# A change to a kernel

A Trainium2 kernel in raw Bass. Each change is traced through the code before it is run; then its result is given, and at the end why.

## The inputs

From the reference program:

~~~python
D_MODEL = 1024
BATCH = 1
SEQ = 128
DEPTH = 2
DEC_BATCH = 1
DEC_SEQ = 256
PAST_LEN = 128
GRID_W = 64
N_MIXERS = 2
N_CONV_LAYERS = (DEPTH + 1) // 2
N_DN_LAYERS = DEPTH // 2
D_FF = 2816
CONV_WIDTH = 31
DN_HEADS = 8
DN_DK = 128
DN_DV = 128
DN_QK = DN_HEADS * DN_DK
DN_VD = DN_HEADS * DN_DV
DN_PROJ = 2 * DN_QK + 2 * DN_VD + 4 * DN_HEADS
DN_SHORT_CONV = 3
DN_CHUNK = 64
N_MOD = 9
DEEPNORM_ALPHA = (2.0 * DEPTH) ** 0.25
DEEPNORM_BETA = (8.0 * DEPTH) ** -0.25
LN_EPS = 1e-5
kernel_name = "hybrid_conv_deltanet_flow_step"
_drawn_inputs = setup_inputs
def setup_inputs(seed: int = 0) -> dict:
    key = jax.random.key(seed)
    ks = jax.random.split(key, 32)
    f32 = jnp.float32
    nrm = lambda i, shape, s: jax.random.normal(ks[i], shape, f32) * s
    d = D_MODEL
    dt = jnp.exp(jax.random.uniform(ks[24], (N_DN_LAYERS, 2, DN_HEADS), f32, np.log(1e-3), np.log(1e-1)))
    return {
        "x_prompt": nrm(0, (BATCH, SEQ, d), 1.0),
        "x_sample": nrm(1, (DEC_BATCH, DEC_SEQ, d), 1.0),
        "state_delta": nrm(2, (DEC_BATCH, N_DN_LAYERS, 2, DN_HEADS, DN_DK, DN_DV), 0.3),
        "c": nrm(3, (DEC_BATCH, d), 1.0),
        "c_ctx": nrm(4, (d,), 1.0),
        "w_mod": nrm(5, (DEPTH, d, N_MOD * d), 0.5 * d ** -0.5),
        "b_mod": nrm(6, (DEPTH, N_MOD * d), 0.02),
        "ln_g": 1.0 + nrm(7, (DEPTH, 3, d), 0.02),
        "ln_b": nrm(8, (DEPTH, 3, d), 0.02),
        "ffn_w_in": nrm(9, (DEPTH, 2, d, 2 * D_FF), d ** -0.5),
        "ffn_w_out": nrm(10, (DEPTH, 2, D_FF, d), DEEPNORM_BETA * D_FF ** -0.5),
        "cv_w1": nrm(11, (N_CONV_LAYERS, d, 2 * d), d ** -0.5),
        "cv_b1": nrm(12, (N_CONV_LAYERS, 2 * d), 0.02),
        "cv_dw": nrm(13, (N_CONV_LAYERS, CONV_WIDTH, d), CONV_WIDTH ** -0.5),
        "cv_dwb": nrm(14, (N_CONV_LAYERS, d), 0.02),
        "cv_ln_g": 1.0 + nrm(15, (N_CONV_LAYERS, d), 0.02),
        "cv_ln_b": nrm(16, (N_CONV_LAYERS, d), 0.02),
        "cv_w2": nrm(17, (N_CONV_LAYERS, d, d), DEEPNORM_BETA * d ** -0.5),
        "cv_b2": nrm(18, (N_CONV_LAYERS, d), 0.02),
        "dn_w_in": nrm(19, (N_DN_LAYERS, d, DN_PROJ), d ** -0.5),
        "dn_conv": nrm(20, (N_DN_LAYERS, DN_SHORT_CONV, 2 * DN_QK + DN_VD), DN_SHORT_CONV ** -0.5),
        "dn_a_log": jnp.log(jax.random.uniform(ks[21], (N_DN_LAYERS, 2, DN_HEADS), f32, 1.0, 16.0)),
        "dn_dt_bias": jnp.log(jnp.expm1(dt)),
        "dn_norm_g": 1.0 + nrm(22, (N_DN_LAYERS, DN_DV), 0.02),
        "dn_w_out": nrm(23, (N_DN_LAYERS, DN_VD, d), DEEPNORM_BETA * DN_VD ** -0.5),
    }
def setup_inputs(seed=0):
    import zlib
    import numpy as np
    out = dict(_drawn_inputs(seed))
    spreads = {}
    factors = {'cv_b1': 8.0,
     'cv_dwb': 8.0,
     'cv_ln_g': 31.196,
     'cv_ln_b': 30.938,
     'cv_b2': 8.0,
     'dn_norm_g': 58.929}
    for name, (base, spread) in spreads.items():
        noise = np.random.default_rng([zlib.crc32(name.encode()), seed]).standard_normal(out[name].shape)
        drawn = base * np.exp(spread * noise) if base else spread * noise
        out[name] = __import__('jax').numpy.asarray(drawn.astype(out[name].dtype))
    for name, factor in factors.items():
        out[name] = (out[name] * factor).astype(out[name].dtype)
    return out
~~~

## The kernel

This version passes the check below. Parts that the changes do not touch are left out, as marked.

~~~python
import numpy as np
import concourse.bass as bass
from concourse import mybir
F32 = mybir.dt.float32
F32R = mybir.dt.float32r
ACT = mybir.ActivationFunctionType
ALU = mybir.AluOpType
ds = bass.ds
P = 128
D = 1024
KC = D // P
DEPTH = 2
DFF = 2816
FC = DFF // P
TP, TS = 128, 256
T = TP + TS
NT = T // P
GW = 64
TAPS = 31
H = 8
ALPHA = (2.0 * DEPTH) ** 0.25
LN_EPS = 1e-5
GROUPS = ((0, 0, TP), (1, TP, T))
RING = 4
DN_BLOCKS = 32
UNITS = (2 * FC + 3 * KC, 2 * KC + KC, 2 * FC + 3 * KC, 2 * FC + 3 * KC, DN_BLOCKS + KC, 2 * FC + 3 * KC)
UNIT0 = tuple(sum(UNITS[:s]) for s in range(6))
FFN_THIRDS = ((0, 8), (8, 15), (15, 22))
COL_BMOD = (0, P)
COL_LNG, COL_LNB = 72, P + 72
COL_DW = 2 * P
# ... lines 32 to 34 left out
MOD_FIRST = 2
MOD_BESIDE_IN = {0: 5, 2: 5}
MOD_BESIDE_OUT = {0: 2, 2: 2, 3: 2}
MOD_COLS = 32
MW = D // 4
def program(nc, x_prompt, x_sample, state_delta, c, c_ctx, w_mod, b_mod, ln_g, ln_b, ffn_w_in, ffn_w_out,
# ... lines 41 to 45 left out
    with ctx:
        def sb(name, shape, dt=F32, where=ctx):
# ... lines 48 to 54 stand in the diff
        h_full = sb("h_full", [P, 4, T])
        w_raw = sb("w_raw", [P, RING, 8, P])
        w_hi = sb("w_hi", [P, RING, 8, P], F32R)
        w_lo = sb("w_lo", [P, RING, 8, P], F32R)
        mod = sb("mod", [P, DEPTH * 72, 2])
        scale1 = sb("scale1", [P, KC, 2])
        h_scale = sb("h_scale", [P, KC, 2])
        h_shift = sb("h_shift", [P, KC, 2])
        gate = sb("gate", [P, KC, 2])
        params = sb("params", [P, 5 * P])
        cond = sb("cond", [P, KC, MOD_COLS])
        ident = sb("ident", [P, P])
# ... lines 67 to 73 stand in the diff
        with ExitStack() as region:
# ... lines 75 to 100 left out
            conv = sb("conv", [P, KC, T], F32, region)
# ... lines 102 to 134 left out
            carrier = sb("carrier", [P, 14], F32, region)
# ... lines 136 to 142 stand in the diff
        inv = h_full[:, 0:2, :].rearrange("p d (t c) -> p d t c", c=P)
        inv_t = h_full[:, 2:4, :].rearrange("p d (t c) -> p d t c", c=P)
        SCAN = ((0, 1, 2), (0, 2, 1))
        LEVELS = 7
        def every_other(ap, n, side):
            if len(ap.shape) == 2:
                return ap.rearrange("p (a s c) -> p a s c", s=2, c=1 << n)[:, :, side]
# ... lines 150 to 155 stand in the diff
            return bank[2 + d] if k != 1 else bank[d]
# ... lines 157 to 160 left out
        table_out = sem("table_out")
# ... lines 162 to 164 left out
        w_lo_ready = sem("w_lo_ready")
        unit_used = sem("unit_used")
        mod_in = [sem(f"mod_in{n}") for n in range(4)]
        mod_used = sem("mod_used")
        mod_copied = sem("mod_copied")
# ... lines 170 to 173 left out
        act_ready = sem("act_ready")
# ... lines 175 to 183 stand in the diff
        sum_v = sem("sum_v")
# ... lines 185 to 187 left out
        normed = sem("normed")
        folded = sem("folded")
        x_ready = sem("x_ready")
        h_ready = sem("h_ready")
        h_hi_ready = sem("h_hi_ready")
        h_lo_ready = sem("h_lo_ready")
# ... lines 194 to 249 left out
        glu_ready = sem("glu_ready")
# ... lines 251 to 256 left out
        conv_mean = sem("conv_mean")
# ... lines 258 to 267 left out
        def norm_of(s):
            return s + (s > 0)
        PE_CHUNK = KC // 2 - 1
# ... lines 271 to 273 left out
        ROW_BESIDE_GLU = 8
# ... lines 275 to 280 stand in the diff
        LAST_UNIT = UNIT0[stages - 1] + UNITS[stages - 1]
        def mod_col(s):
            return 72 * (s // 3) + 24 * (s % 3)
# ... lines 284 to 287 left out
        mod_in_chunk = [MOD_FIRST + sum(MOD_BESIDE_IN.get(k, 0) + MOD_BESIDE_OUT.get(k, 0) for k in range(s)) for s in range(6)]
# ... lines 289 to 401 left out
        def _(pool):
            pool.memset(ident[:, :], 0.0).then_inc(consts, 1)
            pool.wait_ge(consts, 1)
            pool.memset(mean_w[:, :], 1.0 / D).then_inc(consts, 1)
            pool.wait_ge(consts, 2)
            pool.memset(eps[:, :], LN_EPS).then_inc(consts, 1)
            pool.wait_ge(consts, 3)
            pool.memset(table[96:P, 0:2, :], 0.0).then_inc(consts, 1)
# ... lines 410 to 417 stand in the diff
                for o in range(KC):
                    pool.wait_ge(h_hi_ready, KC * k + o + 1)
                    pool.tensor_tensor(h_lo[:, o], h_full[:, o % 4], h_hi[:, o].bitcast(F32), ALU.subtract).then_inc(h_lo_ready, 1)
            def sum_squares(norm):
                for j, (a, b) in enumerate(ADDS):
                    if j < 2:
                        pool.wait_ge(squared, KC * norm + 2 * j + 2)
# ... lines 425 to 430 stand in the diff
                    for tap in range(1, TAPS):
                        n = (TAPS - 1) * o + tap - 1
                        pool.wait_ge(row_tap, n + o + 2)
# ... lines 434 to 440 stand in the diff
            def delta_on_pool():
                done = [0]
                def each(instruction):
                    done[0] += 1
# ... lines 445 to 495 left out
            for s in range(stages):
                if s == 1:
                    pool.wait_ge(mean_ready, s)
                    pool.memset(glu_seq[:, :, :], 0.0).then_inc(pads_ready, 1)
# ... lines 500 to 519 stand in the diff
        def _(act):
            def upper_w(u, slot, lap):
                if not (isinstance(u, int) and u < RING):
                    act.wait_ge(unit_used, u - RING + 1)
                act.wait_ge(w_in[slot], lap * 16)
                act.activation(w_hi[:, slot], w_raw[:, slot], ACT.Copy).then_inc(w_hi_ready, 1)
            def upper_h(k, o):
                act.wait_ge(h_ready, KC * k + o + 1)
                act.activation(h_hi[:, o], h_full[:, o % 4], ACT.Copy).then_inc(h_hi_ready, 1)
            def squares(norm, src):
                for o in range(KC):
                    act.wait_ge(centred, KC * norm + o + 1)
# ... lines 532 to 537 stand in the diff
                        upper_w(u0 + 4 * i + j + RING, j, i + (u0 // RING + 2))
# ... lines 539 to 622 left out
                act.activation(qk_norm[0:H, :], bank[4][0:H, 0:T], ACT.Sqrt, scale=1.0 / P, bias=eps[0:H, :]).then_inc(o_norm_ready, 1)
                for o in range(KC):
                    act.wait_ge(o_gated, H + o + 1)
# ... lines 626 to 633 stand in the diff
            for j in range(2):
                upper_w(j, j, 1)
# ... lines 636 to 639 left out
            for s in range(stages):
                u0 = UNIT0[s]
                if is_ffn[s]:
                    f0 = FC * ffns[s]
                    with act.Fori(0, FC // 2) as i:
                        for q in range(2):
                            act.wait_ge(unit_used, u0 + 4 * i + 2 * q + 2)
                            act.activation(silu_g[:, q], bank[2 + q][:, 0:T], ACT.Silu).then_inc(silu_ready, 1)
                            act.wait_ge(act_ready, f0 + 2 * i + q + 2)
# ... lines 649 to 662 stand in the diff
                        src = glu_row[:, o, :, tap:tap + GW]
                        w = params[:, COL_DW + tap * KC + o:COL_DW + tap * KC + o + 1]
                        if tap == 0:
                            act.wait_ge(glu_ready, o + 2)
# ... lines 667 to 682 left out
                    for tap in range(TAPS):
                        if tap >= 4:
                            act.wait_ge(diag_used, tap - 3)
                        act.activation(diag[:, tap % 4], ident[:, :], ACT.Copy,
                                       scale=params[:, COL_DW + tap * KC + PE_CHUNK:COL_DW + tap * KC + PE_CHUNK + 1]).then_inc(diag_ready, 1)
# ... lines 688 to 690 left out
# ... lines 691 to 697 stand in the diff
                            act.wait_ge(conv_lo, o - 3)
                        act.activation(conv_full[:, o % 4], conv[:, o], ACT.Silu, scale=params[:, COL_CLNG + o:COL_CLNG + o + 1],
                                       bias=params[:, COL_CLNB + o:COL_CLNB + o + 1]).then_inc(conv_act, 1)
                        act.wait_ge(conv_act, o + 1)
                        act.activation(h_hi[:, o], conv_full[:, o % 4], ACT.Copy).then_inc(conv_hi, 1)
                    for o in range(KC):
                        u = u0 + 2 * KC + o
                        act.wait_ge(unit_used, u + 1)
                        if o >= 2:
# ... lines 707 to 724 stand in the diff
                dve.wait_ge(w_hi_ready, u + 1)
                dve.tensor_tensor(w_lo[:, slot], w_raw[:, slot], w_hi[:, slot].bitcast(F32), ALU.subtract).then_inc(w_lo_ready, 1)
# ... lines 727 to 747 left out
            def modulate(k, o, src, scale, shift):
                if KC * k + o >= 4:
                    dve.wait_ge(h_lo_ready, KC * k + o - 3)
                for g, a, b in GROUPS:
# ... lines 752 to 757 stand in the diff
                    dve.tensor_tensor(src[:, o], src[:, o], mean_ps[:, 0:T], ALU.subtract).then_inc(centred, 1)
                for j, (a, b) in enumerate(ADDS):
                    if j < 2:
                        dve.wait_ge(squared, KC * norm + 2 * j + 6)
                    else:
                        dve.wait_ge(sum_v, 3 * norm + 2)
                    dve.tensor_tensor(squares_at[4 + a], squares_at[4 + a], squares_at[4 + b], ALU.add).then_inc(sum_v, 1)
                if meanwhile is not None:
                    meanwhile()
                dve.wait_ge(dev_ready, norm + 1)
                dve.reciprocal(rstd[:, :], rstd[:, :]).then_inc(rstd_ready, 1)
                dve.wait_ge(rstd_ready, norm + 1)
            def conv_on_vector(u0):
# ... lines 771 to 812 left out
                for o in range(KC):
                    glu(o)
                    for j in range(V_BESIDE_GLU):
                        tap_step(*V_TAPS[V_BESIDE_GLU * o + j])
                        if j in (4, 9):
                            u = u0 + 2 * o + (j == 9) + RING
# ... lines 819 to 825 stand in the diff
                with dve.Fori(0, 3 * H // 4) as i:
                    for j in range(4):
                        dve.wait_ge(unit_used, u0 + 4 * i + j + 1)
# ... lines 829 to 968 left out
            for n, started in enumerate((act_ready, r_ready, glu_ready)):
                dve.memset(begun[:, n:n + 1], 0.0).then_inc(started, 1)
            for t in range(5):
                dve.wait_ge(turned, t + 1)
# ... lines 973 to 979 stand in the diff
                copy_mod(g, 0)
                store_mod(g, 0)
# ... lines 982 to 988 stand in the diff
                u0 = UNIT0[s]
                if is_ffn[s]:
                    f0 = FC * ffns[s]
                    def in_pair(pair, beside=None):
                        for q in range(2):
                            if q and beside is not None:
                                copy_mod(mod_in_chunk[s], beside)
                            dve.wait_ge(silu_ready, f0 + 2 * pair + q + 1)
                            dve.tensor_tensor(act_full[:, q], silu_g[:, q], bank[q][:, 0:T], ALU.mult).then_inc(act_ready, 1)
                            dve.wait_ge(act_hi_ready, f0 + 2 * pair + q + 1)
                            dve.tensor_tensor(act_lo[:, ds(2 * pair + q, 1)], act_full[:, ds(q, 1)],
                                              act_hi[:, ds(2 * pair + q, 1)].bitcast(F32), ALU.subtract).then_inc(act_lo_ready, 1)
                            for j in range(2):
                                lower_w(u0 + 4 * pair + 2 * q + j + RING, 2 * q + j)
# ... lines 1003 to 1014 left out
                elif s == 4:
                    delta_on_vector(u0)
                dve.wait_ge(mod_ready, 3 * s + 3)
# ... lines 1018 to 1030 stand in the diff
                        for q in range(12):
                            if q % 3 == 2:
                                add_gated(unit_used, v0 + 12 * i + q + 1, 4 * i + q // 3, bank[(q // 3) % 2])
# ... lines 1034 to 1046 left out
                elif s == 4:
                    for o in range(KC):
                        add_gated(unit_used, u0 + DN_BLOCKS + o + 1, o, bank[2 + o % 2])
# ... lines 1050 to 1072 stand in the diff
                dve.tensor_copy(x_rows[:, t, 512 * half:512 * half + 512], bank[n % 4][:, :]).then_inc(rows_ready, 1)
        @block.tensor
        def _(pe):
# ... lines 1076 to 1079 left out
            def unit(u, slot, ps, hi, lo, chunks, first=True, last=True):
                pe.wait_ge(w_lo_ready, u + 1)
                for n, k in enumerate(chunks):
                    mm = split_product(ps, slot, n, hi[:, k], lo[:, k], first and n == 0, last and n == len(chunks) - 1)
                mm.then_inc(unit_used, 1)
            def units_of_input(u, slots, ready, count):
                pe.wait_ge(w_lo_ready, u + 2)
                for k in range(KC):
                    pe.wait_ge(ready, count + k + 1)
                    for slot, ps in slots:
# ... lines 1090 to 1095 stand in the diff
            def variance(norm):
                for o in range(KC):
                    pe.wait_ge(squared, KC * norm + o + 1)
                    keep_warm(1)
                for j, done in enumerate((sum_g, sum_v)):
                    pe.wait_ge(done, 3 * norm + 3)
                    mm = pe.matmul(var_ps[:, 0:T], mean_w[:, :], squares_at[4 * j], start=(j == 0), stop=(j == 1))
                mm.then_inc(var_added, 1)
                keep_warm(2)
                pe.wait_ge(dev_ready, norm + 1)
                keep_warm(10)
                pe.wait_ge(rstd_ready, norm + 1)
                keep_warm(10)
# ... lines 1109 to 1116 left out
            def turn_mod(g0, i):
                if not (isinstance(i, int) and g0 + i == 0):
                    pe.wait_ge(mod_ready, i + g0)
                pe.wait_ge(mod_copied, i + g0 + 1)
                for e in range(2):
# ... lines 1122 to 1133 stand in the diff
                        pe.wait_ge(v_stored, b - 1)
                    for t in range(NT):
                        mm = pe.transpose(bank[6 + b % 2][:, t * P:(t + 1) * P], v_silu[:, b % 2, t * P:(t + 1) * P], ident[:, :])
                    mm.then_inc(v_turned, 1)
# ... lines 1138 to 1282 left out
                for h in range(H):
                    if h >= 2:
                        pe.wait_ge(o_gated, H + h - 1)
                    pe.matmul(bank[h % 2][:, 0:T], ident[0:H, h:h + 1].to_broadcast([H, P]), qk_norm[0:H, :],
                              start=True, stop=True).then_inc(o_spread, 1)
                units_of_input(u0 + DN_BLOCKS, ((0, bank[2]), (1, bank[3])), o_lo, 0)
# ... lines 1289 to 1294 stand in the diff
                pe.wait_ge(table_in[t], 16 * loads[t])
                if t == 4:
                    pe.wait_ge(table_out, 1)
                pe.transpose(bank[t % 4][:, 0:P], table[:, t, :], ident[:, :]).then_inc(turned, 1)
# ... lines 1299 to 1308 left out
            for g in range(MOD_FIRST):
                for k in range(KC):
                    mod_slice(g, 0, k)
                turn_mod(g, 0)
            for s in range(stages):
# ... lines 1314 to 1347 stand in the diff
                                mod_slice(mod_out_chunk[s], i, k)
# ... lines 1349 to 1362 stand in the diff
                        first, final = tap == 0, tap == TAPS - 1
                        pe.matmul(bank[6][:, 0:TP], diag[:, tap % 4], glu_seq[:, PE_CHUNK, tap:tap + TP], start=first, stop=final)
                        pe.matmul(bank[7][:, 0:TS].rearrange("p (g w) -> p g w", w=GW), diag[:, tap % 4], glu_row[:, PE_CHUNK, :, tap:tap + GW],
                                  start=first, stop=final).then_inc(diag_used, 1)
                    order = [o for o in range(KC - 1) if o != PE_CHUNK] + [PE_CHUNK, KC - 1]
                    for n, o in enumerate(order):
                        if o == PE_CHUNK:
                            pe.wait_ge(tap_p, 2)
                        else:
                            if n == KC - 1:
                                keep_warm(8)
                            pe.wait_ge(tap_v, v_taps_done(o))
                        if o < PE_CHUNK:
# ... lines 1376 to 1382 stand in the diff
                        if o == 0:
# ... lines 1384 to 1403 stand in the diff
        'dn_w_in', 'dn_conv', 'dn_a_log', 'dn_dt_bias', 'dn_norm_g', 'dn_w_out']
# ... lines 1405 to 1419 left out
~~~

## The check

Each version is built for the chip and then run in the instruction-level simulator with its race detector on. The run must end, and the outputs must be finite and agree with the reference within bounds. A version can fail by a data race, a semaphore race, a deadlock, NaN or inf, wrong values, a read of memory that it has not written, or a refusal by the build. The simulator fills memory that was never written with NaN and refuses most reads of bytes that still belong to an earlier tile.

## Change 1, to the kernel above

~~~diff
--- before.py
+++ after.py
@@ -48,7 +48,7 @@
             return where.enter_context(nc.sbuf_tensor(name, shape, dt))
         def sem(name):
             return ctx.enter_context(nc.semaphore(name))
-        x = sb("x", [P, KC, T])
+        z = sb("z", [P, KC, T])
         r = sb("r", [P, KC, T])
         h_hi = sb("h_hi", [P, KC, T], F32R)
         h_lo = sb("h_lo", [P, KC, T], F32R)
@@ -67,7 +67,11 @@
         mean_w = sb("mean_w", [P, P])
         eps = sb("eps", [P, 1])
         begun = sb("begun", [P, 4])
-        r_sum = sb("r_sum", [P, T])
+        rest_sum = sb("rest_sum", [P, T])
+        resid_g = sb("resid_g", [P, DEPTH * 3 * KC])
+        resid_b = sb("resid_b", [P, DEPTH * 3 * KC])
+        tok_mean, tok_mean2, tok_var, tok_dev, tok_rstd, tok_shift = (
+            sb(n, [P, NT]) for n in ("tok_mean", "tok_mean2", "tok_var", "tok_dev", "tok_rstd", "tok_shift"))
         square = sb("square", [P, 4, T])
         k_head = sb("k_head", [P, T])
         rstd = sb("rstd", [P, T])
@@ -136,7 +140,7 @@
         mod_rows = square[:, 0, 0:MW]
         lin = step_p[:, :, :, :].rearrange("p d t c -> p d (t c)")
         v_silu = v_beta[:, :, :, :].rearrange("p d t c -> p d (t c)")
-        z = r
+        half_sum, half_mean = k_head, rstd
         decay = square[:, 0:2, :].rearrange("p d (t c) -> p d t c", c=P)
         q_decay = square[:, 2:4, :]
         q_head = rstd
@@ -150,6 +154,8 @@
             return ap.rearrange("p t (a s c) -> p t a s c", s=2, c=1 << n)[:, :, :, side]
         bank = [ctx.enter_context(nc.psum_tensor(f"bank{n}", [P, 512], F32)) for n in range(8)]
         mean_ps, var_ps = bank[4], bank[5]
+        half_ps, sum_ps, sq_ps = bank[4], bank[5], bank[4]
+        rstd_ps, shift_ps = bank[5], bank[4]
         mod_ps = bank[6][:, 0:MW]
         mod_turned_ps = bank[7][:, 0:2 * P]
         def u_bank(k, d):
@@ -175,9 +181,23 @@
         act_hi_ready = sem("act_hi_ready")
         act_lo_ready = sem("act_lo_ready")
         r_ready = sem("r_ready")
-        r_scaled = sem("r_scaled")
-        r_summed = sem("r_summed")
+        resid_ready = sem("resid_ready")
+        resid_consts = sem("resid_consts")
+        half_summed = sem("half_summed")
+        half_mean_ready = sem("half_mean_ready")
+        half_mean_stored = sem("half_mean_stored")
+        lowered = sem("lowered")
+        shifted = sem("shifted")
+        sq_ready = sem("sq_ready")
+        sq_summed = sem("sq_summed")
+        rest_summed = sem("rest_summed")
         mean_ready = sem("mean_ready")
+        sq_added = sem("sq_added")
+        tok_step = sem("tok_step")
+        tok_dev_ready = sem("tok_dev_ready")
+        rstd_spread = sem("rstd_spread")
+        shift_spread = sem("shift_spread")
+        scaled = sem("scaled")
         centred = sem("centred")
         squared = sem("squared")
         sum_g = sem("sum_g")
@@ -275,6 +295,12 @@
         def v_taps_done(o):
             return (TAPS + 1) * (o + 1 - (o > PE_CHUNK)) + (2 * GR - 1) * max(0, o + 1 - KC // 2)
         squares_at = [square[:, n] for n in range(4)] + [h_full[:, n] for n in range(4)]
+        CENTRED = (4, 0, 1, 5, 2, 3, 6, 7)
+        def wait_centred(engine, s, o):
+            if o < 4:
+                engine.wait_ge(shifted, 4 * s + o + 1)
+            else:
+                engine.wait_ge(r_ready, KC * s + o + 2)
         ADDS = ((0, 1), (2, 3), (0, 2))
         DN_CONSTS = 15 + 6 * LEVELS
         GATE_A_BETA = 5
@@ -410,8 +436,6 @@
             pool.wait_ge(consts, 4)
             pool.memset(cond[:, :, :], 0.0).then_inc(consts, 1)
             pool.wait_ge(consts, 5)
-            pool.memset(r_sum[:, :], 0.0).then_inc(r_summed, 1)
-            pool.wait_ge(r_summed, 1)
             pool.affine_select(out=ident[:, :], in_=ident[:, :], compare_op=ALU.not_equal, fill=1.0, base=0,
                                pattern=[[-1, P]], channel_multiplier=1).then_inc(consts, 1)
             def lower_h(k):
@@ -425,6 +449,30 @@
                     else:
                         pool.wait_ge(sum_g, 3 * norm + 2)
                     pool.tensor_tensor(squares_at[a], squares_at[a], squares_at[b], ALU.add).then_inc(sum_g, 1)
+            def residual(k):
+                for o in range(KC):
+                    if k == 0:
+                        pool.wait_ge(h_ready, o + 1)
+                        pool.tensor_scalar(r[:, o], r[:, o], ALPHA, 0.0, ALU.mult, ALU.add).then_inc(resid_ready, 1)
+                    else:
+                        n = (k - 1) * KC + o
+                        pool.tensor_scalar(r[:, o], r[:, o], resid_g[:, n:n + 1], resid_b[:, n:n + 1],
+                                           ALU.mult, ALU.add).then_inc(resid_ready, 1)
+            def sums(s):
+                for o in range(3):
+                    pool.wait_ge(r_ready, KC * s + o + 3)
+                    if o:
+                        pool.wait_ge(half_summed, 3 * s + o)
+                    pool.tensor_tensor(half_sum[:, :], half_sum[:, :] if o else r[:, 0], r[:, o + 1], ALU.add).then_inc(half_summed, 1)
+                for n in range(1, KC - 1):
+                    pool.wait_ge(sq_ready, KC * s + n + 1)
+                    if n > 1:
+                        pool.wait_ge(sq_summed, 6 * s + n - 1)
+                    pool.tensor_tensor(squares_at[0], squares_at[0], squares_at[n], ALU.add).then_inc(sq_summed, 1)
+                    if n == 4:
+                        pool.tensor_tensor(rest_sum[:, :], r[:, 4], r[:, 5], ALU.add).then_inc(rest_summed, 1)
+                pool.wait_ge(rest_summed, 2 * s + 1)
+                pool.tensor_tensor(rest_sum[:, :], rest_sum[:, :], r[:, 6], ALU.add).then_inc(rest_summed, 1)
             def conv_on_pool():
                 for o in range(PE_CHUNK):
                     out = conv[:, o, TP:T].rearrange("p (g w) -> p g w", w=GW)
@@ -434,7 +482,7 @@
                         if n:
                             pool.wait_ge(tap_g, n)
                         pool.tensor_tensor(out, out, row_prod[:, n % 4], ALU.add).then_inc(tap_g, 1)
-                sum_squares(1)
+                sum_squares(0)
                 for o in range(KC):
                     pool.wait_ge(conv_hi, o + 1)
                     pool.tensor_tensor(h_lo[:, o], conv_full[:, o % 4], h_hi[:, o].bitcast(F32), ALU.subtract).then_inc(conv_lo, 1)
@@ -500,20 +548,17 @@
                     pool.wait_ge(pads_ready, 1)
                     pool.memset(glu_row[:, :, :, :], 0.0).then_inc(pads_ready, 1)
                     pool.wait_ge(pads_ready, 2)
-                if s:
-                    pool.wait_ge(mean_ready, s)
-                    pool.memset(r_sum[:, :], 0.0).then_inc(r_summed, 1)
+                if s == 0:
+                    pool.wait_ge(table_out, 2)
+                    pool.tensor_scalar(resid_g[:, :], params[:, COL_LNG:COL_LNG + DEPTH * 3 * KC], ALPHA, 0.0, ALU.mult, ALU.add).then_inc(resid_consts, 1)
+                    pool.tensor_scalar(resid_b[:, :], params[:, COL_LNB:COL_LNB + DEPTH * 3 * KC], ALPHA, 0.0, ALU.mult, ALU.add).then_inc(resid_consts, 1)
+                    pool.wait_ge(resid_consts, 2)
+                residual(s)
                 if s == 4:
                     delta_on_pool()
-                pool.wait_ge(x_ready, KC * (s + 1))
-                pool.tensor_scalar(r[:, :, :], x[:, :, :], ALPHA, 0.0, ALU.mult, ALU.add).then_inc(r_scaled, 1)
                 if s == 1:
                     conv_on_pool()
-                for o in range(KC - 1):
-                    pool.wait_ge(r_ready, KC * s + o + 2)
-                    pool.wait_ge(r_summed, KC * s + o + 1)
-                    pool.tensor_tensor(r_sum[:, :], r_sum[:, :], r[:, o], ALU.add).then_inc(r_summed, 1)
-                sum_squares(norm_of(s))
+                sums(s)
                 if s + 1 < stages:
                     lower_h(s + 1)
         @block.scalar
@@ -532,6 +577,19 @@
                     act.activation(squares_at[o], src[:, o], ACT.Square).then_inc(squared, 1)
                 act.wait_ge(var_added, norm + 1)
                 act.activation(rstd[:, :], var_ps[:, 0:T], ACT.Sqrt, bias=eps[:, :]).then_inc(dev_ready, 1)
+            def centred_squares(s, a, b):
+                for n in range(a, b):
+                    wait_centred(act, s, CENTRED[n])
+                    act.activation(squares_at[n], r[:, CENTRED[n]], ACT.Square).then_inc(sq_ready, 1)
+            def sqrt_table():
+                act.activation(begun[:, 2:3], eps[:, :], ACT.Sqrt)
+            def modulate(k, o):
+                if o >= 4 or k:
+                    act.wait_ge(h_lo_ready, KC * k + o - 3)
+                act.wait_ge(normed, KC * (k - 1) + o + 1)
+                for g, a, b in GROUPS:
+                    last = act.activation(h_full[:, o % 4, a:b], r[:, o, a:b], ACT.Identity, scale=h_scale[:, o, g:g + 1], bias=h_shift[:, o, g:g + 1])
+                last.then_inc(h_ready, 1)
             def delta_on_scalar(u0):
                 with act.Fori(0, 2 * H // 4) as i:
                     for j in range(4):
@@ -626,8 +684,16 @@
                     act.activation(h_hi[:, o], h_full[:, o % 4], ACT.Copy).then_inc(o_hi, 1)
                 for o in range(KC):
                     u = u0 + DN_BLOCKS + o + RING
+                    if o == KC - 1:
+                        centred_squares(4, 6, 7)
+                        sqrt_table()
+                        centred_squares(4, 7, 8)
                     if u < LAST_UNIT:
                         upper_w(u, o % RING, u // RING + 1)
+                    if o == 5:
+                        centred_squares(4, 0, 3)
+                    if o == 6:
+                        centred_squares(4, 3, 6)
             act.wait_ge(table_out, 5)
             act.activation(cond[:, :, 0], params[:, COL_CCTX:COL_CCTX + KC], ACT.Silu).then_inc(cond_ready, 1)
             act.activation(cond[:, :, 1], params[:, COL_C:COL_C + KC], ACT.Silu).then_inc(cond_ready, 1)
@@ -649,14 +715,15 @@
                             act.activation(act_hi[:, ds(2 * i + q, 1)], act_full[:, ds(q, 1)], ACT.Copy).then_inc(act_hi_ready, 1)
                             for j in range(2):
                                 upper_w(u0 + 4 * i + 2 * q + j + RING, 2 * q + j, i + (u0 // RING + 2))
-                    if s == stages - 1:
-                        for q in range(3 * KC - RING):
+                    for q in range(3 * KC):
+                        if q == 3 * KC - 1:
+                            sqrt_table()
+                            centred_squares(s, 7, 8)
+                        if s < stages - 1 or q < 3 * KC - RING:
                             upper_w(u0 + 2 * FC + q + RING, q % RING, (u0 + 2 * FC + q) // RING + 2)
-                    else:
-                        with act.Fori(0, 2) as i:
-                            for q in range(12):
-                                upper_w(u0 + 2 * FC + 12 * i + q + RING, q % RING,
-                                        i * 3 + ((u0 + 2 * FC + q) // RING + 2))
+                        if q in (15, 18, 21):
+                            n = {15: 0, 18: 3, 21: 6}[q]
+                            centred_squares(s, n, min(n + 3, 7))
                 elif s == 1:
                     def row_product(o, tap):
                         n = (TAPS - 1) * o + tap - 1
@@ -691,7 +758,7 @@
                     for ps, a, b in ((bank[6], 0, TP), (bank[7], TP, T)):
                         act.activation(conv[:, PE_CHUNK, a:b], ps[:, 0:b - a], ACT.Identity,
                                        bias=params[:, COL_DWB + PE_CHUNK:COL_DWB + PE_CHUNK + 1]).then_inc(tap_p, 1)
-                    squares(1, conv)
+                    squares(0, conv)
                     for o in range(KC):
                         act.wait_ge(conv_normed, o + 1)
                         if o >= 4:
@@ -707,18 +774,31 @@
                             act.wait_ge(r_ready, KC * s + o)
                         act.activation(y_biased[:, o % 2], bank[o % 2][:, 0:T], ACT.Identity,
                                        bias=params[:, COL_B2 + o:COL_B2 + o + 1]).then_inc(y_ready, 1)
+                        if o == KC - 1:
+                            centred_squares(s, 6, 7)
+                            sqrt_table()
+                            centred_squares(s, 7, 8)
+                        if o in (5, 6):
+                            centred_squares(s, 3 * o - 15, 3 * o - 12)
                         if u + RING < LAST_UNIT:
                             upper_w(u + RING, o % RING, (u + RING) // RING + 1)
                 elif s == 4:
                     delta_on_scalar(u0)
-                squares(norm_of(s), r)
-                for o in range(KC):
-                    act.wait_ge(normed, KC * s + o + 1)
-                    n = (s // 3 * 3 + s % 3) * KC + o
-                    act.activation(x[:, o], r[:, o], ACT.Identity, scale=params[:, COL_LNG + n:COL_LNG + n + 1],
-                                   bias=params[:, COL_LNB + n:COL_LNB + n + 1]).then_inc(x_ready, 1)
-                    if s + 1 < stages:
+                act.wait_ge(tok_step, 5 * s + 3)
+                act.activation(tok_dev[:, :], tok_var[:, :], ACT.Sqrt, bias=eps[:, :]).then_inc(tok_dev_ready, 1)
+                if s + 1 < stages:
+                    act.wait_ge(folded, 3 * s + 3)
+                    modulate(s + 1, 0)
+                    for o in range(KC):
+                        if o + 1 < KC:
+                            modulate(s + 1, o + 1)
                         upper_h(s + 1, o)
+                else:
+                    for o in range(KC):
+                        act.wait_ge(normed, KC * s + o + 1)
+                        n = s * KC + o
+                        act.activation(r[:, o], r[:, o], ACT.Identity, scale=params[:, COL_LNG + n:COL_LNG + n + 1],
+                                       bias=params[:, COL_LNB + n:COL_LNB + n + 1]).then_inc(x_ready, 1)
         @block.vector
         def _(dve):
             def lower_w(u, slot):
@@ -752,6 +832,51 @@
                     last = dve.tensor_scalar(h_full[:, o % 4, a:b], src[:, o, a:b], scale[:, o, g:g + 1],
                                              shift[:, o, g:g + 1], ALU.mult, ALU.add)
                 last.then_inc(h_ready, 1)
+            def take_half_mean(s):
+                dve.wait_ge(half_mean_ready, s + 1)
+                dve.tensor_scalar(half_mean[:, :], half_ps[:, 0:T], 2.0, None, ALU.mult).then_inc(half_mean_stored, 1)
+                dve.wait_ge(half_mean_stored, s + 1)
+            def lower_mean(s, chunks):
+                for o in chunks:
+                    dve.tensor_tensor(r[:, o], r[:, o], half_mean[:, :], ALU.subtract).then_inc(shifted if o < 4 else lowered, 1)
+            def before_gate(s, o):
+                if o == 4:
+                    take_half_mean(s)
+                    lower_mean(s, (4, 5))
+                if o == 6:
+                    lower_mean(s, (6, 7))
+                if o >= 4:
+                    dve.wait_ge(lowered, 4 * s + o - 3)
+            def after_gate(s, o):
+                if o == 4:
+                    lower_mean(s, (0, 1))
+                if o == 5:
+                    lower_mean(s, (2, 3))
+            def token_scales(s):
+                dve.wait_ge(mean_ready, s + 1)
+                dve.tensor_copy(tok_mean[:, :], sum_ps[:, 0:NT]).then_inc(tok_step, 1)
+                dve.wait_ge(tok_step, 5 * s + 1)
+                dve.tensor_tensor(tok_mean2[:, :], tok_mean[:, :], tok_mean[:, :], ALU.mult).then_inc(tok_step, 1)
+                dve.wait_ge(tok_step, 5 * s + 2)
+                dve.wait_ge(sq_added, s + 1)
+                dve.tensor_tensor(tok_var[:, :], sq_ps[:, 0:NT], tok_mean2[:, :], ALU.subtract).then_inc(tok_step, 1)
+                dve.wait_ge(tok_dev_ready, s + 1)
+                dve.reciprocal(tok_rstd[:, :], tok_dev[:, :]).then_inc(tok_step, 1)
+                dve.wait_ge(tok_step, 5 * s + 4)
+                dve.tensor_tensor(tok_shift[:, :], tok_mean[:, :], tok_rstd[:, :], ALU.mult).then_inc(tok_step, 1)
+            def normalise(s, last_unit):
+                def scale(o):
+                    dve.tensor_tensor(r[:, o], r[:, o], rstd_ps[:, 0:T], ALU.mult).then_inc(scaled, 1)
+                dve.wait_ge(rstd_spread, s + 1)
+                scale(0)
+                dve.wait_ge(shift_spread, s + 1)
+                for o in range(KC):
+                    if o + 1 < KC:
+                        scale(o + 1)
+                    dve.wait_ge(scaled, KC * s + o + 1)
+                    dve.tensor_tensor(r[:, o], r[:, o], shift_ps[:, 0:T], ALU.subtract).then_inc(normed, 1)
+                    if o == 1 and last_unit is not None:
+                        lower_w(last_unit, last_unit % RING)
             def deviation(norm, src, mean_there, count, meanwhile=None):
                 dve.wait_ge(mean_there, count)
                 for o in range(KC):
@@ -819,7 +944,7 @@
                             lower_w(u, u % RING)
                 for o, tap in V_TAPS[V_BESIDE_GLU * KC:]:
                     tap_step(o, tap)
-                deviation(1, conv, conv_mean, 1)
+                deviation(0, conv, conv_mean, 1)
                 for o in range(KC):
                     dve.tensor_tensor(conv[:, o], conv[:, o], rstd[:, :], ALU.mult).then_inc(conv_normed, 1)
             def delta_on_vector(u0):
@@ -973,7 +1098,7 @@
                 dve.tensor_copy(params[:, t * P:(t + 1) * P], bank[t % 4][:, 0:P]).then_inc(table_out, 1)
             for o in range(KC):
                 dve.wait_ge(turned, 5 + o + 1)
-                dve.tensor_copy(x[:, o], bank[o % 2][:, 0:T]).then_inc(x_ready, 1)
+                dve.tensor_copy(r[:, o], bank[o % 2][:, 0:T]).then_inc(x_ready, 1)
             for j in range(2):
                 lower_w(j, j)
             for g in range(MOD_FIRST):
@@ -982,7 +1107,7 @@
             scale_of(0)
             dve.wait_ge(small, 1)
             for o in range(KC):
-                modulate(0, o, x, scale1, mod[:, mod_col(0):mod_col(0) + KC])
+                modulate(0, o, r, scale1, mod[:, mod_col(0):mod_col(0) + KC])
             for j in range(2, RING):
                 lower_w(j, j)
             for s in range(stages):
@@ -1018,13 +1143,15 @@
                 dve.tensor_scalar(gate[:, :, :], mod[:, mod_col(s) + 2 * KC:mod_col(s) + 3 * KC, :],
                                   0.5 if is_ffn[s] else 1.0, None, ALU.mult).then_inc(small, 1)
                 dve.wait_ge(small, 2 * s + 2)
-                dve.wait_ge(r_scaled, s + 1)
+                dve.wait_ge(resid_ready, KC * (s + 1))
                 def add_gated(done, count, o, ps):
+                    before_gate(s, o)
                     dve.wait_ge(done, count)
                     for g, a, b in GROUPS:
                         last = dve.scalar_tensor_tensor(r[:, ds(o, 1), a:b], ps[:, a:b].unsqueeze(1), gate[:, ds(o, 1), g:g + 1],
                                                         r[:, ds(o, 1), a:b], ALU.mult, ALU.add)
                     last.then_inc(r_ready, 1)
+                    after_gate(s, o)
                 if is_ffn[s]:
                     v0 = u0 + 2 * FC
                     def out_body(i, units):
@@ -1050,23 +1177,10 @@
                         if o < KC - 1 and u0 + DN_BLOCKS + o + RING < LAST_UNIT:
                             lower_w(u0 + DN_BLOCKS + o + RING, o % RING)
                 more = s + 1 < stages
-                def meanwhile():
+                if more:
                     fold(s)
-                    lower_w(u0 + UNITS[s] - 1 + RING, (u0 + UNITS[s] - 1) % RING)
-                deviation(norm_of(s), r, mean_ready, s + 1, meanwhile if more else None)
-                if more:
-                    dve.wait_ge(folded, 3 * s + 3)
-                def normalise(o):
-                    dve.tensor_tensor(r[:, o], r[:, o], rstd[:, :], ALU.mult).then_inc(normed, 1)
-                normalise(0)
-                for o in range(KC):
-                    if 0 < o < KC - 1:
-                        normalise(o + 1)
-                    if more:
-                        dve.wait_ge(normed, KC * s + o + 1)
-                        modulate(s + 1, o, r, h_scale, h_shift)
-                    if o == 0:
-                        normalise(1)
+                token_scales(s)
+                normalise(s, u0 + UNITS[s] - 1 + RING if more else None)
             for n in range(2 * NT):
                 half, t = n // NT, n % NT
                 dve.wait_ge(turned, 5 + KC + n + 1)
@@ -1090,6 +1204,50 @@
                         mm = split_product(ps[:, 0:T], slot, k, h_hi[:, k], h_lo[:, k], k == 0, k == KC - 1)
                         if k == KC - 1:
                             mm.then_inc(unit_used, 1)
+            def first_units(u, banks, k0):
+                pe.wait_ge(w_lo_ready, u + 2)
+                for step in range(KC + 2):
+                    for first, k in ((0, step), (2, step - 2)):
+                        if not 0 <= k < KC:
+                            continue
+                        if first == 2 and k == 0:
+                            pe.wait_ge(w_lo_ready, u + 4)
+                        if first == 0:
+                            pe.wait_ge(h_hi_ready, k0 + k + 1)
+                        for slot in (first, first + 1):
+                            pe.matmul(banks[slot][:, 0:T], w_hi[:, slot, k], h_hi[:, k], start=(k == 0), stop=False)
+                        for slot in (first, first + 1):
+                            pe.matmul(banks[slot][:, 0:T], w_lo[:, slot, k], h_hi[:, k], start=False, stop=False)
+                        if first == 0:
+                            pe.wait_ge(h_lo_ready, k0 + k + 1)
+                        for slot in (first, first + 1):
+                            mm = pe.matmul(banks[slot][:, 0:T], w_hi[:, slot, k], h_lo[:, k], start=False, stop=(k == KC - 1))
+                            if k == KC - 1:
+                                mm.then_inc(unit_used, 1)
+            def half_mean_of(s):
+                pe.wait_ge(half_summed, 3 * s + 3)
+                pe.matmul(half_ps[:, 0:T], mean_w[:, :], half_sum[:, :], start=True, stop=True).then_inc(half_mean_ready, 1)
+            def token_sums(ps, src, first, last):
+                for t in range(NT):
+                    mm = pe.matmul(ps[:, t:t + 1], src[:, t * P:(t + 1) * P], mean_w[:, 0:1], start=(first and t == 0), stop=last,
+                                   skip_group_check=True)
+                return mm
+            def moments(s):
+                pe.wait_ge(rest_summed, 2 * s + 2)
+                token_sums(sum_ps, rest_sum, True, False)
+                pe.wait_ge(sq_summed, 6 * s + 6)
+                token_sums(sq_ps, squares_at[0], True, False)
+                pe.wait_ge(r_ready, KC * (s + 1) + 1)
+                token_sums(sum_ps, r[:, KC - 1], False, True).then_inc(mean_ready, 1)
+                pe.wait_ge(sq_ready, KC * (s + 1))
+                token_sums(sq_ps, squares_at[KC - 1], False, True).then_inc(sq_added, 1)
+                keep_warm(2)
+                for ps, src, step, done in ((rstd_ps, tok_rstd, 4, rstd_spread), (shift_ps, tok_shift, 5, shift_spread)):
+                    pe.wait_ge(tok_step, 5 * s + step)
+                    for t in range(NT):
+                        mm = pe.matmul(ps[:, t * P:(t + 1) * P], src[:, t:t + 1].to_broadcast([P, P]), ident[:, :], start=True, stop=True)
+                    mm.then_inc(done, 1)
+                keep_warm(6)
             def keep_warm(n):
                 for _ in range(n):
                     pe.matmul(bank[7][:, 0:P], mean_w[:, :], ident[:, :], start=True, stop=True)
@@ -1122,12 +1280,10 @@
                     mm = pe.transpose(mod_turned_ps[:, e * P:(e + 1) * P], mod_rows[:, e * P:(e + 1) * P], ident[:, :])
                 mm.then_inc(mod_turned, 1)
             def delta_on_tensor(u0):
-                with pe.Fori(0, 2 * H // 4) as i:
+                first_units(u0, bank[0:4], KC * 4)
+                with pe.Fori(1, 2 * H // 4) as i:
                     for j in range(4):
-                        if j == 0:
-                            units_of_input(u0 + 4 * i, ((0, bank[0]), (1, bank[1])), h_lo_ready, KC * 4)
-                        elif j >= 2:
-                            unit(u0 + 4 * i + j, j, bank[j][:, 0:T], h_hi, h_lo, range(KC))
+                        unit(u0 + 4 * i + j, j, bank[j][:, 0:T], h_hi, h_lo, range(KC))
                 def turn_v(b):
                     pe.wait_ge(silu_done, 2 * H + b + 1)
                     if b >= 2:
@@ -1289,6 +1445,8 @@
                 for o in range(2, KC):
                     pe.wait_ge(r_ready, KC * 4 + o)
                     unit(u0 + DN_BLOCKS + o, o % RING, bank[2 + o % 2][:, 0:T], h_hi, h_lo, range(KC))
+                    if o == 4:
+                        half_mean_of(4)
             pe.wait_ge(consts, 6)
             loads = (2, 2, 1, 2, 7)
             for t in range(5):
@@ -1314,34 +1472,42 @@
                 u0 = UNIT0[s]
                 if is_ffn[s]:
                     f0 = FC * ffns[s]
-                    def in_pair(pair, eighth=0, beside=None):
+                    def in_pair(pair, eighth=0, beside=None, first=False):
+                        if first:
+                            first_units(u0, (bank[0], bank[2], bank[1], bank[3]), KC * s)
                         for q in range(2):
                             for j, ps in ((2 * q, bank[q]), (2 * q + 1, bank[2 + q])):
-                                if j == 0:
-                                    units_of_input(u0 + 4 * pair, ((0, bank[0]), (1, bank[2])), h_lo_ready, KC * s)
-                                elif j >= 2:
+                                if not first:
+                                    if j % 2 == 0:
+                                        pe.wait_ge(act_ready, f0 + 2 * pair + q)
                                     unit(u0 + 4 * pair + j, j, ps[:, 0:T], h_hi, h_lo, range(KC))
                                 if beside is not None:
                                     for k in in_slices(eighth + j):
                                         mod_slice(mod_in_chunk[s], beside, k)
-                            pe.wait_ge(act_ready, f0 + 2 * pair + q + 1)
                     if s in MOD_BESIDE_IN:
-                        with pe.Fori(0, MOD_BESIDE_IN[s]) as i:
+                        in_pair(0, 0, 0, first=True)
+                        in_pair(1, 4, 0)
+                        turn_mod(mod_in_chunk[s], 0)
+                        with pe.Fori(1, MOD_BESIDE_IN[s]) as i:
                             in_pair(2 * i, 0, i)
                             in_pair(2 * i + 1, 4, i)
                             turn_mod(mod_in_chunk[s], i)
                         for pair in range(2 * MOD_BESIDE_IN[s], FC // 2):
                             in_pair(pair)
                     else:
-                        with pe.Fori(0, FC // 2) as i:
+                        in_pair(0, first=True)
+                        with pe.Fori(1, FC // 2) as i:
                             in_pair(i)
+                    pe.wait_ge(act_ready, f0 + FC)
                     v0 = u0 + 2 * FC
-                    with pe.Fori(0, 2) as i:
+                    for i in range(2):
                         for q in range(12):
                             a, b = FFN_THIRDS[q % 3]
                             pe.wait_ge(act_lo_ready, f0 + b)
                             unit(v0 + 12 * i + q, q % RING, bank[(q // 3) % 2][:, 0:T], act_hi, act_lo, range(a, b),
                                  first=(a == 0), last=(b == FC))
+                            if i and q == 2:
+                                half_mean_of(s)
                             if q % 3 == 2:
                                 pe.wait_ge(r_ready, KC * s + 4 * i + q // 3 + 1)
                             for k in out_slices(s, q):
@@ -1349,14 +1515,13 @@
                             if s in MOD_BESIDE_OUT and q == KC + 1:
                                 turn_mod(mod_out_chunk[s], i)
                 elif s == 1:
-                    with pe.Fori(0, KC // 2) as i:
+                    first_units(u0, (bank[0], bank[2], bank[1], bank[3]), KC * s)
+                    with pe.Fori(1, KC // 2) as i:
                         for q in range(2):
                             for j, ps in ((2 * q, bank[q]), (2 * q + 1, bank[2 + q])):
-                                if j == 0:
-                                    units_of_input(u0 + 4 * i, ((0, bank[0]), (1, bank[2])), h_lo_ready, KC * s)
-                                elif j >= 2:
-                                    unit(u0 + 4 * i + j, j, ps[:, 0:T], h_hi, h_lo, range(KC))
-                            pe.wait_ge(glu_ready, 2 * i + q + 1)
+                                if j % 2 == 0:
+                                    pe.wait_ge(glu_ready, 2 * i + q)
+                                unit(u0 + 4 * i + j, j, ps[:, 0:T], h_hi, h_lo, range(KC))
                     pe.wait_ge(glu_ready, KC + 1)
                     for tap in range(TAPS):
                         pe.wait_ge(diag_ready, tap + 1)
@@ -1376,7 +1541,7 @@
                             pe.wait_ge(tap_g, (TAPS - 1) * (o + 1))
                         mm = pe.matmul(mean_ps[:, 0:T], mean_w[:, :], conv[:, o], start=(n == 0), stop=(n == KC - 1))
                     mm.then_inc(conv_mean, 1)
-                    variance(1)
+                    variance(0)
                     for o in range(KC):
                         if o >= 2:
                             pe.wait_ge(y_ready, o - 1)
@@ -1384,20 +1549,18 @@
                             units_of_input(u0 + 2 * KC, ((0, bank[0]), (1, bank[1])), conv_lo, 0)
                         elif o >= 2:
                             unit(u0 + 2 * KC + o, o % RING, bank[o % 2][:, 0:T], h_hi, h_lo, range(KC))
+                        if o == 4:
+                            half_mean_of(s)
                 elif s == 4:
                     delta_on_tensor(u0)
-                pe.wait_ge(r_summed, KC * (s + 1))
-                pe.matmul(mean_ps[:, 0:T], mean_w[:, :], r_sum[:, :], start=True, stop=False)
-                pe.wait_ge(r_ready, KC * (s + 1) + 1)
-                pe.matmul(mean_ps[:, 0:T], mean_w[:, :], r[:, KC - 1], start=False, stop=True).then_inc(mean_ready, 1)
-                variance(norm_of(s))
+                moments(s)
             for n in range(2 * NT):
                 half, t = n // NT, n % NT
-                pe.wait_ge(x_ready, KC * stages + 4 * half + 4)
+                pe.wait_ge(x_ready, KC + 4 * half + 4)
                 if n >= 4:
                     pe.wait_ge(rows_ready, n - 3)
                 for o in range(4):
-                    mm = pe.transpose(bank[n % 4][:, o * P:(o + 1) * P], x[:, 4 * half + o, t * P:(t + 1) * P], ident[:, :])
+                    mm = pe.transpose(bank[n % 4][:, o * P:(o + 1) * P], r[:, 4 * half + o, t * P:(t + 1) * P], ident[:, :])
                 mm.then_inc(turned, 1)
 _INS = ['x_prompt', 'x_sample', 'state_delta', 'c', 'c_ctx', 'w_mod', 'b_mod', 'ln_g', 'ln_b', 'ffn_w_in', 'ffn_w_out',
         'cv_w1', 'cv_b1', 'cv_dw', 'cv_dwb', 'cv_ln_g', 'cv_ln_b', 'cv_w2', 'cv_b2',
~~~

### Trace

1. Hunks in order.
 - `x` becomes `z`. `r_sum` goes, and `rest_sum`, `resid_g`, `resid_b` and the six `tok_*` tiles come in.
 - `half_sum, half_mean` alias `k_head, rstd`. `mod_rows = square[:, 0, 0:MW]` stands unchanged beside them.
 - Banks 4 and 5 get the names `half_ps`, `sum_ps`, `sq_ps`, `rstd_ps`, `shift_ps`. Semaphores are renamed and added; `CENTRED` and `wait_centred` are new.
 - Pool: `residual` and `sums` replace `r_sum`; the conv norm becomes index 0.
 - ACT: `centred_squares` runs inside the output units; `modulate` moves here from DVE.
 - DVE: half-mean subtraction around `add_gated`, then `token_scales` and `normalise`.
 - PE: `first_units`, `half_mean_of`, `token_sums`, `moments`; the output loop becomes a Python loop.

2. Residual. For k = 0 Pool waits `h_ready, o + 1` before scaling `r[:, o]`, so DVE's `modulate(0, o, r, ...)` has read that chunk. For k > 0 Pool has already passed `lower_h(k)`, whose last wait is `h_hi_ready` 8k+8. That follows the ACT `modulate` reads of `r`. `resid_g` and `resid_b` are written first and followed by `resid_consts` 2. Closed.

3. Counts of `r_ready`. The `begun` memset gives 1, so chunk o of stage s is done at 8s+o+2. `sums` waits 8s+o+3 for chunk o+1, which agrees. At s = 0, o = 0 that is 3, meaning chunks 0 and 1 are done. `half_summed` reaches 3, `half_mean_of` waits 3s+3, and DVE takes the half mean before chunk 4's gate. PE issues `half_mean_of` at i = 1, q = 2, before its wait on chunk 4. Does that close a cycle? Chunk 3's `r_ready` needs only unit 11, so no.

4. Order of the squares. `CENTRED` = 4,0,1,5,2,3,6,7. After q = 15 ACT does n = 0..2, for chunks 4,0,1. Chunk 4 needs units 12 to 14, and chunks 0 and 1 need `lower_mean(s, (0, 1))` after gate 4. At q = 18 chunks 5,2,3 need unit 17. At q = 21 chunk 6 needs unit 20. ACT has seen unit q complete each time through `upper_w`'s `unit_used` wait, or, at q = 21 in the last stage, the DVE counts alone supply it. No hang here.

5. Moments. `token_sums` starts the bank with `start=(first and t == 0)`. By the Trainium skill's PSUM page, that first matmul clears the written-bits of the whole bank in its quadrants. Columns t = 1, 2 then overwrite where the bits are clear, and the second pass accumulates. `sum_ps` is bank 5 and `sq_ps` bank 4. `half_ps` in bank 4 was read before `shifted` began, and the squares depend on that. `rstd_ps` overwrites bank 5 only after `tok_step` 4, later than both reads. Closed.

6. What else lives where the early squares go? `squares_at[n]` for n = 0..3 is `square[:, n]`, and `mod_rows` is columns 0 to 255 of `square[:, 0]`. Formerly the squares were written after every `r_ready` of the stage. Now they are written mid-loop. Does the modulation still use `mod_rows` then?

7. PE's output loop for s in 0, 2, 3: `if s in MOD_BESIDE_OUT and q == KC + 1: turn_mod(mod_out_chunk[s], i)`. With `MOD_BESIDE_OUT = {0: 2, 2: 2, 3: 2}` and i = 0, 1, the turns come after units 9 and 21. `turn_mod` waits `mod_copied` and then transposes `mod_rows[:, e * P:(e + 1) * P]` for e = 0, 1, reading all 256 columns. So `mod_rows` must hold chunk i = 1 up to unit 21.

8. ACT at q = 15 runs `centred_squares(s, 0, 3)`, whose first write is `squares_at[0]`, all 384 columns. Its waits are `wait_centred(act, s, 4)`, that is `r_ready` 8s+6. Nothing there names `mod_turned` or `mod_copied`. Can it slip behind the turn at unit 21? The squares precede `upper_w` for q = 16, which makes unit 20's weights. PE's unit 20 waits `w_lo_ready`, which DVE raises after `w_hi_ready`. ACT is strict FIFO by the Trainium skill, so in stage 0 this write is issued ahead of unit 20 and of the turn.

9. The copy into `mod_rows` is made by `copy_mod` on DVE. Its body and its place in `out_body` are left out, but `turn_mod` needs it done for i = 1. Either placement fails. If the copy ends before the square is written, the transpose at unit 21 reads squares in place of modulation rows. If it comes after, it replaces 256 of the 384 columns of chunk 4's square, or of Pool's running sum.

10. Is there an order hidden in Pool's side? Pool's adds read and write `squares_at[0]` for n = 1..6, waiting only `sq_ready` 8s+n+1 and `sq_summed`. For n = 1 and 2 they become ready after the q = 15 block. PE between units 15 and 21 waits on `w_lo_ready`, `act_lo_ready` and `r_ready`; it waits on `sq_summed` only in `moments`. PE's `half_mean_of` waits `half_summed`, which covers only the earlier adds. DVE gating chunks 4 to 6 waits `unit_used` and `lowered`. Nothing printed orders Pool's writes of `square[:, 0]` against PE's read at unit 21, or against a late DVE copy.

11. Does the first turn (i = 0, unit 9) matter? It precedes unit 14 in PE's queue, and the chunk-4 square depends on unit 14. That turn is safe, so the conflict is confined to i = 1. Stage 0 already meets it: `mod_in_chunk` and `mod_out_chunk` are both live there.

12. `k_head` as `half_sum` and `rstd` as `half_mean` in stage 4: the output units come after the delta work that uses `k_head` and `q_head`, and `o_hi` stands between. The delta lines are largely left out, so this stays unproved but is later than stage 0 anyway. `h_full` as `squares_at[4..7]` is rewritten by `modulate` only after `normed`, which follows `sq_added`; that closes.

13. Forecast: the early squares share `square[:, 0]` with a live `mod_rows` in stage 0. Pool's accumulation there has no order with PE's transpose of the same bytes, so the race detector should speak first. Wrong values lie behind it on every schedule.

Verdict before the run: it fails with a data race (chance of passing: 6 in 100).

### Result

The version failed with a data race.

~~~text
RaceCondition: Single-core race (core 0)
WRITE(square) without proper synchronization with prior op WRITE(square) which is Pool instruction #38, but this WRITE is only synchronized with Pool instructions through #32.
Prior Instruction I-1542 :  PL TensorTensor wait:S[sq_summed]>=4 out=[dt.float32@square_set:[[1536, 128], [1, 384]]] in=[dt.float32@square_set:[[1536, 128], [1, 384]], dt.float32@h_full_set+384:[[1536, 128], [1, 384]]] op=AluOpType.add  update:S[sq_summed]++1
Current Instruction I-4392 : DVE TensorCopy wait:S[mod_used]>=72 out=[dt.float32@square_set:[[1536, 128], [1, 256]]] in=[dt.float32@bank6_set:[[512, 128], [1, 256]]]  update:S[mod_copied]++1
~~~

## Trying a fix

Steps 8 to 10 found this. Pool's `sq_summed>=4` add (n = 5) is the message's prior write of `square`; DVE's 256-column copy, `mod_used>=72`, is `mod_copied`'s ninth, `mod_rows` at i = 1. `mod_rows` needs other bytes; `z` is likely idle outside stage 4.

~~~diff
--- before.py
+++ after.py
@@ -138,5 +138,5 @@
             ab = sb("ab", [P, NT, 4 * H], F32, region)
             carrier = sb("carrier", [P, 14], F32, region)
-        mod_rows = square[:, 0, 0:MW]
+        mod_rows = z[:, 0, 0:MW]
         lin = step_p[:, :, :, :].rearrange("p d t c -> p d (t c)")
         v_silu = v_beta[:, :, :, :].rearrange("p d t c -> p d (t c)")
~~~

The early squares and the modulation rows no longer share bytes, and no space is added. The last turn stands in stage 3, ahead of stage 4's units in PE's queue, so writes of `z` that wait on those units follow it. The use of `z` in left-out delta lines is likely confined to stage 4. Later faults, in the token moments or the changed stages 1 and 4, may have been hidden. Chance of passing: 72 in 100.

The patched version passed the check.

The run confirms that moving `mod_rows` to `z` clears this race and that the simulator's detector reports no other; no chip run was made. The patch cures the fault by giving the rows other bytes. No wait is added and the early squares stay. It gives up the freedom of 256 columns of `z` chunk 0 before stage 0 and in stages 0, 2 and 3. That `z` is idle outside stage 4 was a guess at left-out lines, as was counting the copy as `mod_copied`'s ninth.

## Why change 1 failed

The rule comes from the message and the code: two engines may touch the same bytes, at least one of them writing, only where waits order the two accesses. Before change 1 the stage's squares waited on `centred`, which DVE raises in `deviation`, after the output loop that the modulation chunks run beside. DVE's own order therefore kept its copies ahead of them. The Trainium skill's page Trainium Architecture — The Big Picture calls unsynchronised access a real hazard; on a chip the sums or the modulation rows could be corrupted (not run).

The trace in hindsight. The forecast was right. Steps 6 to 10 decided it; step 9 foresaw the DVE copy landing on Pool's running sum, the pair the message names.

Step 9's "Either placement fails" and step 13's "Wrong values lie behind it on every schedule" hold by the printed waits, though the run stopped at the race and shows no values. By step 8 the first square precedes unit 20, and so the turn after unit 21. `turn_mod` waits `mod_copied`, and PE reads the sums in `moments` only after that turn, so the copy falls either before that square is written or before the sums are read.

Step 9 rested on the left-out `copy_mod` and `out_body`; the message now shows the copy writing 256 columns. Step 10's list of waits is incomplete: PE also waits `mod_ready` and `mod_copied` in `turn_mod`, and DVE waits `half_mean_ready` before chunk 4's gate. That last wait covers Pool only through the third `half_summed` add, which is Pool #32 when counted back from the n = 5 add at #38. Step 12 left the `k_head` and `rstd` aliases of stage 4 unproved from the printed lines. The patched version keeps them and passed.

To carry over. When a change moves writes to a scratch buffer earlier in a stage, list every alias of that buffer still live there, and look for waits that place each alias's write and read both before the moved writes or both after the last read of what they wrote.
